# A change to a kernel

A Trainium2 kernel in Tile. Each change is traced through the code before it is run; then its result is given, and at the end why.

## The inputs

From the reference program:

~~~python
D_MODEL = 2048
BATCH = 1
SEQ = 256
DEPTH = 1
DEC_BATCH = 8
DEC_SEQ = 4
PAST_LEN = 2048
PAGE_SIZE = 128
MIX_WIDTH = D_MODEL
GLA_WIDTH = MIX_WIDTH // 2
HGRN_WIDTH = MIX_WIDTH - GLA_WIDTH
GLA_HEADS = 4
GLA_DK = GLA_WIDTH // 2 // GLA_HEADS
GLA_DV = GLA_WIDTH // GLA_HEADS
GLA_RANK = 16
GLA_TAU = 16.0
HGRN_EXPAND = 128
HGRN_HEADS = HGRN_WIDTH // HGRN_EXPAND
HGRN_DI = HGRN_WIDTH // HGRN_HEADS
D_FF = ((8 * D_MODEL // 3 + 255) // 256) * 256
CHUNK = 64
EPS = 1e-6
IN_SIZES = (GLA_HEADS * GLA_DK,
            GLA_HEADS * GLA_DK,
            GLA_WIDTH,
            GLA_RANK,
            GLA_WIDTH,
            HGRN_HEADS * HGRN_EXPAND,
            HGRN_HEADS * HGRN_EXPAND,
            HGRN_WIDTH,
            HGRN_WIDTH)
IN_WIDTH = sum(IN_SIZES)
kernel_name = "hymba_gla_hgrn2_macaron_step"
_drawn_inputs = setup_inputs
def setup_inputs(seed: int = 0) -> dict:
    key = jax.random.key(seed)
    ks = jax.random.split(key, 16)
    f32 = jnp.float32
    def nrm(k, shape, scale):
        return jax.random.normal(k, shape, f32) * scale
    return {
        "x_prompt": nrm(ks[0], (BATCH, SEQ, D_MODEL), 1.0),
        "x_sample": nrm(ks[1], (DEC_BATCH, DEC_SEQ, D_MODEL), 1.0),
        "state_gla": nrm(ks[2], (DEPTH, DEC_BATCH, GLA_HEADS, GLA_DK, GLA_DV), 1.0),
        "state_hgrn": nrm(ks[3], (DEPTH, DEC_BATCH, HGRN_HEADS, HGRN_EXPAND, HGRN_DI), 1.0),
        "norm_gains": 1.0 + nrm(ks[4], (DEPTH, 6, D_MODEL), 0.02),
        "ffn1_w_in": nrm(ks[5], (DEPTH, D_MODEL, 2 * D_FF), D_MODEL ** -0.5),
        "ffn1_w_out": nrm(ks[6], (DEPTH, D_FF, D_MODEL), D_FF ** -0.5),
        "ffn2_w_in": nrm(ks[7], (DEPTH, D_MODEL, 2 * D_FF), D_MODEL ** -0.5),
        "ffn2_w_out": nrm(ks[8], (DEPTH, D_FF, D_MODEL), D_FF ** -0.5),
        "mix_w_in": nrm(ks[9], (DEPTH, D_MODEL, IN_WIDTH), D_MODEL ** -0.5),
        "gla_w_gate_up": nrm(ks[10], (DEPTH, GLA_RANK, GLA_HEADS * GLA_DK), GLA_RANK ** -0.5),
        "gla_b_gate": nrm(ks[11], (DEPTH, GLA_HEADS * GLA_DK), 0.01),
        "gla_norm": 1.0 + nrm(ks[12], (DEPTH, GLA_DV), 0.02),
        "hgrn_gamma": nrm(ks[13], (DEPTH, HGRN_HEADS * HGRN_EXPAND), 0.1),
        "hgrn_norm": 1.0 + nrm(ks[14], (DEPTH, HGRN_DI), 0.02),
        "mix_w_out": nrm(ks[15], (DEPTH, MIX_WIDTH, D_MODEL), MIX_WIDTH ** -0.5),
    }
def setup_inputs(seed=0):
    import zlib
    import numpy as np
    out = dict(_drawn_inputs(seed))
    spreads = {}
    factors = {'gla_b_gate': 8.0, 'gla_norm': 5.893, 'hgrn_norm': 5.808}
    for name, (base, spread) in spreads.items():
        noise = np.random.default_rng([zlib.crc32(name.encode()), seed]).standard_normal(out[name].shape)
        drawn = base * np.exp(spread * noise) if base else spread * noise
        out[name] = __import__('jax').numpy.asarray(drawn.astype(out[name].dtype))
    for name, factor in factors.items():
        out[name] = (out[name] * factor).astype(out[name].dtype)
    return out
~~~

## The kernel

This version passes the check below. Parts that the changes do not touch are left out, as marked.

~~~python
import math
from contextlib import ExitStack
import concourse.bass as bass
import concourse.tile as tile
from concourse import mybir
from concourse.masks import make_identity
from concourse._compat import with_exitstack
F32 = mybir.dt.float32
F32R = mybir.dt.float32r
U8 = mybir.dt.uint8
AF = mybir.ActivationFunctionType
ALU = mybir.AluOpType
PSUM = bass.MemoryType.PSUM
P = 128
TP = 256
TS = 32
T = TP + TS
NB = 8
ST = 4
D = 2048
KT = D // P
DFF = 5632
CH = 512
NCH = DFF // CH
EPS = 1e-6
LEVELS = 8
QSCALE = 128.0 ** -0.5
RAW_BUFS = 3
# ... lines 29 to 35 stand in the diff
        self.tc, self.nc, self.rawp, self.hlp = tc, tc.nc, rawp, hlp
        self.srcs, self.raws, self.parts = [], {}, {}
        self.loaded = self.split = self.used = 0
        self.extra, self.extra_units = None, ()
        self.behind = None
    def begin_extra(self, pool, units):
        self.extra, self.extra_units = pool, units
    def add(self, src):
        self.srcs.append(src)
    def load_parts(self, queues):
        raw = self.rawp.tile([P, 1024], F32, name=f"raw{self.loaded}", tag="raw")
        self.raws[self.loaded] = raw
        self.loaded += 1
        for k, queue in enumerate(queues):
            queue.dma_start(raw[:, k * 512:(k + 1) * 512], self.srcs[0][:, k, :])
            yield
    def load(self):
        i, src = self.loaded, self.srcs[self.loaded]
        raw = self.rawp.tile([P, 1024], F32, name=f"raw{i}", tag="raw")
        if isinstance(src, list):
            for c, part in src:
                w = part.shape[2]
                self.nc.sync.dma_start(raw.rearrange("p (a b) -> p a b", b=512)[:, :, c:c + w], part)
        else:
            self.nc.sync.dma_start(raw.rearrange("p (a b) -> p a b", b=src.shape[2]), src)
        self.raws[i] = raw
        self.loaded += 1
    def fill(self):
        while self.loaded < min(len(self.srcs), self.split + RAW_BUFS):
            self.load()
    def part(self):
        for _ in self.pieces(1):
            pass
    def pieces(self, n):
        i = self.split
        raw = self.raws.pop(i)
        pool = self.extra if i in self.extra_units else self.hlp
        h = pool.tile([P, 1024], F32R, name=f"wh{i}", tag="wh")
        l = pool.tile([P, 1024], F32R, name=f"wl{i}", tag="wl")
        self.parts[i] = (h, l)
        self.split += 1
        for c in range(0, 1024, 1024 // n):
            c = slice(c, c + 1024 // n)
            if i + c.start == 0 and n > 1:
                i1 = self.nc.vector.tensor_copy(h[:, c], raw[:, c]).ins
            else:
                i1 = self.nc.scalar.activation(h[:, c], raw[:, c], AF.Copy).ins
            i2 = self.nc.vector.tensor_tensor(l[:, c], raw[:, c], h[:, c].bitcast(F32), op=ALU.subtract).ins
            yield i1, i2
    def room(self):
        more = self.split in self.extra_units
        held = sum((i in self.extra_units) == more for i in range(self.used, self.split))
        return held < (2 if more else HL_BUFS)
    def ahead(self, most=99):
        if self.behind is not None:
            behind, self.behind = self.behind, None
            with ExitStack() as es:
                for ins in behind:
                    es.enter_context(self.tc.issue_after(ins))
                self.ahead(most)
            return
        self.fill()
        while self.split < len(self.srcs) and self.room() and most:
            self.part()
            self.fill()
            most -= 1
    def next(self):
        if self.used >= self.split:
            self.ahead()
        p = self.parts.pop(self.used)
        self.used += 1
        return p
def trunk_kernel(tc, *args):
    with tc.tile_pool(name="guard", bufs=1) as pool:
        span = pool.tile([P, 2, 12], F32, name="span")
        over = pool.tile([1, 1], mybir.dt.int32, name="over")
        again = trunk(tc, *args, (span, over))
        with tc.If(again > 0, preferred_fallthrough_block=True, label="again"):
            trunk(tc, *args, None)
@with_exitstack
def trunk(ctx, tc, x_prompt, x_sample, state_gla, state_hgrn, norm_gains, f1_in, f1_out, f2_in, f2_out,
# ... lines 117 to 119 left out
    V, S, G, PE = nc.vector, nc.scalar, nc.gpsimd, nc.tensor
    blockwise = guard is not None
    span, over = guard or (None, None)
    const = ctx.enter_context(tc.tile_pool(name="const", bufs=1))
# ... lines 124 to 144 left out
        ins = S.activation(out, in_, func, **kw).ins
# ... lines 146 to 149 left out
        return mmp.tile([P, 512], F32, name=name, tag="mm")
    def auxtile(name):
        return aux.tile([P, 512], F32, name=name, tag="aux")
    W = Weights(tc, rawp, hlp)
    def block_units(w, col, k0, nk, width=512):
        per = 1024 // width
        for k in range(k0, k0 + nk, per):
            W.add(w[k * P:(k + per) * P, col:col + width].rearrange("(k p) c -> p k c", p=P))
    def pair_units(w, col0, col1, nk):
        for k in range(0, nk, 2):
            W.add([(256 * i, w[k * P:(k + 2) * P, c:c + 256].rearrange("(k p) c -> p k c", p=P))
                   for i, c in enumerate((col0, col1))])
    def ffn_ops():
        ops = [("in", 0, 1)]
        for c in range(1, NCH - 1):
            ops += [("in", c, 1), ("out", c - 1, 1)]
        return ops + [("in", NCH - 1, 1), ("out", NCH - 2, 2)]
    def ffn_units(w_in, w_out):
        for kind, c, n in ffn_ops():
            if kind == "in":
                block_units(w_in, c * CH, 0, KT)
                block_units(w_in, DFF + c * CH, 0, KT)
            else:
                for o in range(4):
                    block_units(w_out, o * 512, 4 * c, 4 * n)
    HORDER = [("hfq", 0), ("hi", 0), ("hfq", 1), ("hi", 1), ("hfq", 2), ("hfq", 3)]
    def wider(n):
        return {i for i in range(n - 44, n + 4) if i // 2 % 3 == (n + 2) // 2 % 3}
    ffn_units(f1_in[0], f1_out[0])
    mixer_start = len(W.srcs)
    mi = mix_in[0]
    for g in range(2):
        pair_units(mi, 256 * g, 512 + 256 * g, KT)
        block_units(mi, 1024 + 512 * g, 0, KT)
    for kind, g in HORDER:
        if kind == "hi":
            block_units(mi, 5136 + 512 * g, 0, KT)
        else:
            pair_units(mi, 4112 + 256 * g, 3088 + 256 * g, KT)
    for col in (2064, 2576, 6160, 6672):
        block_units(mi, col, 0, KT)
    for o in range(4):
        block_units(mix_out[0], o * 512, 0, KT)
    ffn2_start = len(W.srcs)
    ffn_units(f2_in[0], f2_out[0])
    ident = const.tile([P, P], F32, name="ident")
    make_identity(nc, ident)
    onesD = const.tile([P, P], F32, name="onesD")
    G.memset(onesD, 1.0 / D)
    epst = const.tile([P, 1], F32, name="epst")
    G.memset(epst, EPS)
    gate = const.tile([P, 3], F32, name="gate")
    prm = const.tile([P, 111], F32, name="prm")
    hg1 = const.tile([P, 2 * KT], F32, name="hg1")
    lb = const.tile([P, 8], F32, name="lb")
    omlb = const.tile([P, 8], F32, name="omlb")
    AHEAD = 4
    UPDATED = 8
    EARLY = 4
    x = [xpool.tile([P, T], F32, name=f"x{k}") for k in range(KT)]
    y = [xpool.tile([P, T], F32, name=f"y{k}") for k in range(KT)]
    xh = [xpool.tile([P, T], F32R, name=f"xh{k}") for k in range(KT)]
    xl = [xpool.tile([P, T], F32R, name=f"xl{k}") for k in range(KT)]
    rt = xpool.tile([P, T], F32, name="rt")
    rp = xpool.tile([P, T], F32, name="rp")
    acc = xpool.tile([P, T], F32, name="acc")
    def gain(i, k):
        return prm[:, i * KT + k:i * KT + k + 1]
    def split_to(parts, src, col):
        i1 = S.activation(parts[0], src, AF.Copy, scale=col).ins
        i2 = V.scalar_tensor_tensor(parts[1], src, col, parts[0].bitcast(F32), op0=ALU.mult, op1=ALU.subtract).ins
        return i1, i2
    def split_x(gi, k):
        return split_to((xh[k], xl[k]), x[k], gain(gi, k))
    first = ExitStack()
    ldp = first.enter_context(tc.tile_pool(name="ld", bufs=4, side="right"))
    stage = ldp.tile([96, P], F32, name="stage", bufs=1)
    stage2 = ldp.tile([P, P], F32, name="stage2", bufs=1)
    xins = [ldp.tile([P, 3, 512], F32, name=f"xin{s}", tag="xin") for s in range(4)]
    def load_prompt(c0, c1):
# ... lines 230 to 251 stand in the diff
    G.dma_start(stage2[12:14, :], gla_norm.rearrange("o (k p) -> (o k) p", p=P))
    G.dma_start(stage2[14:15, :], hgrn_norm)
    warm = auxtile("warm")
    for _ in range(WARM):
        last = PE.transpose(warm[:, 0:P], ident, ident).ins
# ... lines 257 to 263 stand in the diff
        for t in range(2):
            PE.transpose(tp[:, t * P:(t + 1) * P], xins[s][:, t, c], ident)
        first.last = PE.transpose(tp[:, TP:TP + P], xins[s][:, 2, c], ident).ins
        if k == 0:
            i1, i2 = split_to((xh[k], xl[k]), tp[:, 0:T], gain(0, k))
            return S.activation(x[k], tp[:, 0:T], AF.Copy).ins, i2
        if k < 4:
            V.tensor_copy(x[k], tp[:, 0:T])
            return split_to((xh[k], xl[k]), tp[:, 0:T], gain(0, k))
        if k % 2:
            S.activation(x[k], tp[:, 0:T], AF.Copy)
# ... lines 275 to 281 stand in the diff
                es.enter_context(tc.issue_after(i))
            chain["pin"] = f(*args)
    pieces = W.pieces(2)
    after((), lambda: next(pieces))
    after((), x_tile, 0)
    with tc.issue_after(first.last):
        for _ in range(WARM // 4):
            PE.transpose(warm[:, 0:P], ident, ident)
    made = []
# ... lines 291 to 297 stand in the diff
            pieces = W.pieces(2)
# ... lines 299 to 306 stand in the diff
    def prm2():
# ... lines 308 to 315 stand in the diff
        V.tensor_tensor(lb, gam, lb, op=ALU.subtract)
        act(lb, lb, AF.Exp)
        V.reciprocal(omlb, lb)
        V.tensor_tensor(omlb, lb, omlb, op=ALU.mult)
        V.tensor_tensor(lb, omlb, omlb, op=ALU.subtract)
        V.tensor_scalar(omlb, lb, -1.0, 1.0, op0=ALU.mult, op1=ALU.add)
    def sq_add(src, k, pool=0, late=KT, n=KT):
        sq = acc if k == 0 else sqp.tile([P, T], F32, name="sq", tag="sq")
        if k < late:
            ins = S.activation(sq, src, AF.Square).ins
        else:
            ins = V.tensor_tensor(sq, src, src, op=ALU.mult).ins
        if 0 < k < n:
            (G if k < pool else V).tensor_tensor(acc, acc, sq, op=ALU.add)
        return sq, ins
    def mean_cols(ms, parts, c0, c1, start):
        for i, part in enumerate(parts):
            for t, toks in enumerate(part):
                ins = PE.matmul(ms[:, c0 + t:c0 + t + 1], toks, onesD[:, 0:1], start=start and i + t == 0,
                                stop=i == len(parts) - 1, skip_group_check=True).ins
        rc = colp.tile([P, c1 - c0], F32, name="rc", tag="rc")
        act(rc, ms[:, c0:c1], AF.Sqrt, bias=epst)
        V.reciprocal(rc, rc)
        return rc, ins
    def spread(rc, name):
        ps = auxtile(name)
        for t in range(3):
            eye = ident if t < 2 else ident[:, P - TS:P]
            PE.matmul(ps[:, t * P:min(t * P + P, T)], rc[:, t:t + 1].broadcast_to([P, P]), eye, start=t == 0,
                      stop=True, skip_group_check=True)
        return ps
    def rstd(dst, parts, name):
        ms = auxtile(name)
        for i, part in enumerate(parts):
            PE.matmul(ms[:, 0:T], onesD, part, start=i == 0, stop=i == len(parts) - 1)
        act(dst, ms[:, 0:T], AF.Sqrt, bias=epst)
        return V.reciprocal(dst, dst).ins
    class PreNorm:
        def __init__(self, name, update, ahead, made=None):
            self.name, self.update, self.ahead, self.late, self.made = name, update, ahead, [], made
        def tick0(self, k):
            if k + self.ahead < KT:
                self.split = self.update(k + self.ahead)
        def tick1(self, k):
            if k < 8:
                with tc.issue_after(self.split[0]), tc.issue_after(self.split[1]):
                    for j in (2 * k, 2 * k + 1):
                        sq_add(x[j], j)
            if k == 9:
                ins = rstd(rt, (acc,), self.name)
                behind = [G.memset(gate[:, 0:1], 0.0).ins, V.tensor_copy(gate[:, 1:2], epst).ins,
                          S.activation(gate[:, 2:3], epst, AF.Copy).ins]
                with ExitStack() as es:
                    for i in behind:
                        order(i, ins)
                        es.enter_context(tc.issue_after(i))
                    for f in self.late:
                        f()
    class Fill:
        def __init__(self, pool, name, gains, gnext):
            self.gnext, self.name = gnext, name
            self.gains = pool.tile([P, EARLY], F32, name=f"{name}g")
            V.tensor_tensor(self.gains, gains[:, 0:EARLY], prm[:, gnext * KT:gnext * KT + EARLY], op=ALU.mult)
            self.tiles = [[[pool.tile([P, T], F32R, name=f"{name}{n}{p}{k}") for p in "hl"] for k in range(EARLY)]
                          for n in "xy"]
        def old(self):
            for k in range(EARLY):
                split_to(self.tiles[0][k], x[k], gain(self.gnext, k))
        def new(self, k):
            if k < EARLY:
                split_to(self.tiles[1][k], y[k], self.gains[:, k:k + 1])
        def products(self, mm, ps):
            self.ps = auxtile(self.name)
            n = 0
            for dst, parts in ((ps, self.tiles[0]), (self.ps[:, 0:T], self.tiles[1])):
                for k in range(EARLY):
                    for ready in mm(dst, k, parts[k], dst is not ps and k == EARLY - 1):
                        with ExitStack() as es:
                            if n >= 2:
                                es.enter_context(tc.issue_after(self.mean))
                            ready()
                        n += 1
                        if n == 8:
                            self.go()
        def scaled(self):
            self.sum = sqp.tile([P, T], F32, name="fsum", tag="pn")
            S.activation(self.sum, self.ps[:, 0:T], AF.Copy)
            V.tensor_tensor(self.sum, self.sum, self.scale[:, 0:T], op=ALU.mult)
        def total(self, ps):
            V.tensor_tensor(self.sum, self.sum, ps, op=ALU.add)
            return self.sum
    def post_norm(gcol, gnext, lasts, name, fill):
        parts = [[sq[:, c:c + P] for c in (0, P, T - P)] for sq in (acc, *(sq for sq, _ in lasts))]
        rc, fill.mean = mean_cols(auxtile(name), parts, 0, 3, True)
        with tc.issue_after(lasts[-1][1]):
            W.ahead(1)
        def update(k):
            V.tensor_tensor(y[k], y[k], fill.scale[:, 0:T], op=ALU.mult)
            ins = V.scalar_tensor_tensor(x[k], y[k], gcol(k), x[k], op0=ALU.mult, op1=ALU.add).ins
            return *split_x(gnext, k), ins
        def go():
            fill.scale = spread(rc, name + "s")
            for k in range(UPDATED):
                with ExitStack() as es:
                    if k == 1:
                        es.enter_context(tc.issue_after(ins[2]))
                    ins = update(k)
                if k == AHEAD:
                    W.behind = ins[:1]
        fill.go = go
        return update
    def block(name, nk, rhs, evac, width=512, tick=None, tail=1, hold=False, most=99, fill=None, made=None):
        nf, per = width // P, 1024 // width
        nu = nk // per
        ps = [mmtile(f"{name}_{f}") for f in range(nf)]
        ws = [W.next() for _ in range(EARLY // per)] if fill else []
        def mm3(dst, w, f, k, parts, start, stop):
            c = (k % per) * width + f * P
# ... lines 434 to 441 stand in the diff
                        made.append(ins)
        if fill:
            fill.products(lambda dst, k, parts, stop: mm3(dst, ws[k // per], 0, k, parts, k == 0, stop), ps[0][:, 0:T])
        for u in range(nu - tail):
            w = ws.pop(0) if ws else W.next()
            for k in range(u * per, (u + 1) * per):
                for f in range(nf):
                    mm(w, f, k)
                if tick is not None:
                    tick(k)
            W.ahead(most)
            if fill and u == 5:
                fill.scaled()
        ws = [W.next() for _ in range(tail)]
        for f in range(nf):
            for k in range((nu - tail) * per, nk):
                mm(ws[k // per - (nu - tail)], f, k)
            evac(f, fill.total(ps[f][:, 0:T]) if fill and f == 0 else ps[f][:, 0:T])
        for k in range((nu - tail) * per, nk):
            if tick is not None:
                tick(k)
        if not hold:
            W.ahead()
    def xrhs(k):
        return xh[k], xl[k]
    def ffn(tag, gcol, gnext, pn, before, fill=None):
        final = gnext is None
        border = []
        with ExitStack() as pools:
            fp = pools.enter_context(tc.tile_pool(name=f"ffn{tag}", bufs=2))
            hid, final_tiles = {}, []
            def do_in(c):
                hh = fp.tile([P, 4, T], F32R, name=f"hh{tag}_{c}", tag="hh")
                hl = fp.tile([P, 4, T], F32R, name=f"hl{tag}_{c}", tag="hl")
                hid[c] = (hh, hl)
                gs = []
                def gate(g):
                    def run():
                        V.tensor_tensor(g, g, rt, op=ALU.mult)
                        act(g, g, AF.Silu)
                    return run
                def ev_gate(f, ps):
                    g = fp.tile([P, T], F32, name="g", tag="g", bufs=6)
                    gs.append(g)
                    if c == 0:
                        V.tensor_copy(g, ps)
                        pn.late.append(gate(g))
                    else:
                        V.tensor_tensor(g, ps, rt, op=ALU.mult)
                        act(g, g, AF.Silu)
                def ev_up(f, ps):
                    u = fp.tile([P, T], F32, name="u", tag="u", bufs=3)
                    V.tensor_tensor(u, ps, rt, op=ALU.mult)
                    V.tensor_tensor(u, u, gs[f], op=ALU.mult)
                    S.activation(hh[:, f, :], u, AF.Copy)
                    V.tensor_tensor(hl[:, f, :], u, hh[:, f, :].bitcast(F32), op=ALU.subtract)
                if c == 0:
                    block(f"gate{tag}_0", KT, xrhs, ev_gate, tick=pn.tick0, most=1 if final else 99, fill=fill,
                          made=pn.made)
                    before.close()
                    if not final:
                        border.append(Border(mixer_start, hg1, gnext))
                else:
                    block(f"gate{tag}_{c}", KT, xrhs, ev_gate)
                if final and c == 0:
                    last_pool()
                block(f"up{tag}_{c}", KT, xrhs, ev_up, tick=pn.tick1 if c == 0 else None)
            lasts, zs = [], []
            def last_pool():
                zp = pools.enter_context(tc.tile_pool(name="last", bufs=1, side="right", reuse_waits="tile"))
                for n, w in (("z", D), ("x", X_EARLY * P)):
                    final_tiles.append((zp.tile([P, 2, w], F32, name=f"{n}T"), zp.tile([P, D // 4], F32, name=f"{n}S"),
                                        zp.tile([P, 4, P], F32, name=f"{n}g")))
            def by_token(src, k, dst, _, group):
                tp = auxtile("tp_f")
                for t in range(2):
                    PE.transpose(tp[:, t * P:(t + 1) * P], src[:, t * P:(t + 1) * P], ident)
                S.activation(dst[:, :, k * P:(k + 1) * P], tp[:, 0:TP].rearrange("p (t c) -> p t c", c=P), AF.Copy)
            def samples(j, _, dst, group):
                tp = auxtile("tp_s")
                PE.transpose(tp[:, 0:P], group[:, j, :], ident)
                S.activation(dst[:, j * P:(j + 1) * P], tp[:, 0:P], AF.Copy)
            def do_out(c, n):
# ... lines 525 to 528 left out
                if end:
                    act_set(AF.Sqrt)
                    if not final:
                        border[0].fill.old()
                for o in range(4):
                    def ev(f, ps):
# ... lines 535 to 539 left out
                        if end:
# ... lines 541 to 544 left out
                            if not final:
                                border[0].fill.new(k)
# ... lines 547 to 574 left out
        return post_norm(gcol, gnext, lasts, f"post{tag}", border[0].fill), border[0]
    def finish(last, rest, zt, xt):
        (zT, zS, _), (xT, xS, _) = zt, xt
        ms = auxtile("postf")
        rc, _ = mean_cols(ms, [[sq[:, t * P:(t + 1) * P] for t in range(2)] for sq in (acc, last)], 0, 2, True)
        four = []
        for sq in (acc, last):
# ... lines 582 to 610 left out
        with tc.issue_after(scale(*banks.pop(0))):
# ... lines 612 to 616 left out
        V.scalar_tensor_tensor(zS, zS, rcs, xS, op0=ALU.mult, op1=ALU.add)
# ... lines 618 to 621 left out
    def mixer(pn, border):
        with ExitStack() as mx:
# ... lines 624 to 656 left out
            def block_masks():
                m = sp[0].tile([P, 3 * P], F32, name="mf", tag="Qv", bufs=1)
                G.memset(m, 1.0)
                for c in (0, 2 * P):
                    G.affine_select(m[:, c:c + P], m[:, c:c + P], pattern=[[1, P]], compare_op=ALU.is_ge, fill=0.0,
# ... lines 662 to 666 left out
                G.affine_select(m4, m4, pattern=[[-ST, NB], [0, ST]], compare_op=ALU.is_ge, fill=0.0, base=0,
                                channel_multiplier=1)
                G.affine_select(m4, m4, pattern=[[ST, NB], [1, ST]], compare_op=ALU.is_ge, fill=0.0, base=0,
# ... lines 670 to 676 left out
            def setup():
# ... lines 678 to 694 left out
                V.tensor_tensor(a32[:, :, 0:16], araw, prm[:, 2 * KT:3 * KT].unsqueeze(2).broadcast_to([P, KT, 16]),
# ... lines 696 to 707 left out
                V.tensor_scalar(hgain, prm[:, 108:111], -0.5, None, op0=ALU.mult)
# ... lines 709 to 726 left out
                return (gp.tile([P, 2, 512], F32, name=f"V{nm}", tag="V"), vs32[-1],
                        gp.tile([96, 512], F32R, name=f"Vs{nm}", tag="Vs"))
# ... lines 729 to 762 left out
            def scan(d, Vt, V32, Vs, gla, ytile0, s0, sp_out, ss_out):
# ... lines 764 to 896 left out
                def out(a):
                    vc = Vt[:, :, a * dv:(a + 1) * dv]
                    po, ss = auxtile("o"), auxtile("os")
                    for j in range(nv):
                        vj = vc[:, :, j * P:(j + 1) * P]
                        c0, c1, c2 = j * TP, j * TP + P, (j + 1) * TP
                        PE.matmul(po[:, c0:c1], vj[:, 0, :], Dg[:, 0, a, :], start=j == 0, stop=True, skip_group_check=True)
                        PE.matmul(po[:, c1:c2], vj[:, 0, :], X[:, a, :], start=False, stop=False, skip_group_check=True)
                        PE.matmul(po[:, c1:c2], vj[:, 1, :], Dg[:, 1, a, :], start=False, stop=True, skip_group_check=True)
                        c0 = TP + j * TS
                        PE.matmul(ss[:, c0:c0 + TS], V32[:, a * dv + j * P:a * dv + (j + 1) * P], Ds[:, a, :],
# ... lines 908 to 954 left out
                def inter_b(a):
                    for j in range(nv):
                        c0 = TP + j * TS
                        PE.matmul(pos[a][1][:, c0:c0 + TS], its[0][:, j * P:(j + 1) * P], sel, start=False, stop=True,
# ... lines 959 to 1264 left out
            def tick(k=None):
                due = list(later)
# ... lines 1267 to 1273 left out
            def step(k):
                if k is not None and gens and gens[0][2] and k < SCAN_LAG:
# ... lines 1276 to 1285 left out
            def ev_gla(d, first):
                def ev(f, ps):
                    dst = d["q"][:, f, :] if f < 2 else d["k"][:, f - 2, :]
                    scale = QSCALE if f < 2 else 1.0
                    if first:
# ... lines 1291 to 1301 left out
            def gla_decay(d, g):
                for f in range(2):
# ... lines 1304 to 1307 left out
                    V.tensor_scalar(z, zp[:, 0:T], prm[:, 96 + a:97 + a], None, op0=ALU.add)
# ... lines 1309 to 1332 left out
            for g in range(2):
                d = group_tiles(f"g{g}")
                block(f"qk{g}", KT, xrhs, ev_gla(d, g == 0), tick=tick if g else pn.tick0, most=99 if g else 1,
                      fill=None if g else border.fill)
# ... lines 1337 to 1350 left out
            for kind, g in HORDER:
# ... lines 1352 to 1359 left out
                for j in list(ds):
# ... lines 1361 to 1409 left out
        border = Border(ffn2_start, prm[:, 3 * KT:], 4)
        border.fill.old()
        for o in range(4):
            def ev(f, ps):
# ... lines 1414 to 1416 left out
                border.fill.new(k)
# ... lines 1418 to 1420 left out
        return post_norm(lambda k: gain(3, k), 4, lasts, "postm", border.fill), border
    class Border:
        def __init__(self, n, gains, gnext):
            self.pools = ExitStack()
            W.begin_extra(self.pools.enter_context(tc.tile_pool(name=f"hx{gnext}", bufs=2, side="right")), wider(n))
            self.fill = Fill(self.pools.enter_context(tc.tile_pool(name=f"fl{gnext}", bufs=1, side="right")),
                             f"fill{gnext}", gains, gnext)
    pn = PreNorm("pre1", turn, 0, made)
    pn.late.append(prm2)
    u, border = ffn(1, lambda k: hg1[:, k:k + 1], 2, pn, first)
# ... lines 1431 to 1433 left out
    ffn(2, lambda k: hg1[:, KT + k:KT + k + 1], None, PreNorm("pre3", u, UPDATED), border.pools, border.fill)
    return guard and nc.values_load(over[0:1, 0:1], min_val=0, max_val=1)
_INS = ["x_prompt", "x_sample", "state_gla", "state_hgrn", "norm_gains", "ffn1_w_in", "ffn1_w_out", "ffn2_w_in",
# ... lines 1437 to 1467 left out
~~~

## The check

Each version is built for the chip and then run in the instruction-level simulator with its race detector on. The run must end, and the outputs must be finite and agree with the reference within bounds. A version can fail by a data race, a semaphore race, a deadlock, NaN or inf, wrong values, a read of memory that it has not written, or a refusal by the build. The simulator fills memory that was never written with NaN and refuses most reads of bytes that still belong to an earlier tile. Tile gives a tile its slot at its first write; tiles of one tag take their slots in the order in which the code first writes them, while other ready work may be reordered; a deadlock over slots is found when the kernel is built.

## Change 1, to the kernel above

~~~diff
--- before.py
+++ after.py
@@ -29,7 +29,7 @@
 HL_BUFS = 4
 SCAN_LAG = 4
 X_EARLY = 8
-WARM = 12
+WARM = 10
 SPAN = 60.0
 class Weights:
     def __init__(self, tc, rawp, hlp):
@@ -230,22 +230,24 @@
         s = c0 // 512
         nc.sync.dma_start(xins[s][:, 0:2, c0 - s * 512:c1 - s * 512],
                           x_prompt[0, :, c0:c1].rearrange("(t p) c -> p t c", p=P))
-    def load_sample(s):
-        nc.sync.dma_start(xins[s][0:TS, 2, :], x_sample[:, :, s * 512:(s + 1) * 512].rearrange("b t c -> (b t) c"))
-    for xin in xins:
-        V.memset(xin[:, 2, :], 0.0)
+    def load_sample(c0, c1):
+        s = c0 // 512
+        V.memset(xins[s][:, 2, c0 - s * 512:c1 - s * 512], 0.0)
+        nc.sync.dma_start(xins[s][0:TS, 2, c0 - s * 512:c1 - s * 512],
+                          x_sample[:, :, c0:c1].rearrange("b t c -> (b t) c"))
     unit = W.load_parts((S, nc.sync))
     S.dma_start(stage, norm_gains.rearrange("o g (k p) -> (o g k) p", p=P))
     load_prompt(0, P)
     next(unit)
-    load_sample(0)
+    load_sample(0, P)
     load_prompt(P, 4 * P)
+    load_sample(P, 4 * P)
     next(unit)
     for s in range(1, 4):
         if s < RAW_BUFS:
             W.load()
         load_prompt(s * 512, (s + 1) * 512)
-        load_sample(s)
+        load_sample(s * 512, (s + 1) * 512)
     G.memset(stage2, 0.0)
     G.dma_start(stage2[0:4, :], gla_b.rearrange("o (k p) -> (o k) p", p=P))
     G.dma_start(stage2[4:12, :], hgrn_gamma.rearrange("o (k p) -> (o k) p", p=P))
@@ -257,7 +259,7 @@
     tp = auxtile("tp_prm")
     with tc.issue_after(last):
         PE.transpose(tp[:, 0:96], stage, ident[0:96, 0:96])
-    V.tensor_copy(prm[:, 0:96], tp[:, 0:96])
+    prm1 = V.tensor_copy(prm[:, 0:96], tp[:, 0:96]).ins
     def x_tile(k):
         s, c = k // 4, slice(k % 4 * P, (k % 4 + 1) * P)
         tp = auxtile(f"tp_x{k}")
@@ -275,7 +277,7 @@
         else:
             V.tensor_copy(x[k], tp[:, 0:T])
         return split_x(0, k)
-    chain = {"pin": ()}
+    chain = {"pin": (prm1,)}
     def after(ins, f, *args):
         with ExitStack() as es:
             for i in (*chain["pin"], *ins):
@@ -291,7 +293,6 @@
     def turn(k):
         nonlocal pieces
         if k == 0:
-            after(made[:1], x_tile, 1)
             after((), lambda: next(pieces))
             after(made[-1:], x_tile, 2)
         elif k == 1:
@@ -299,8 +300,12 @@
             after((), lambda: next(pieces))
             after(made[-1:], x_tile, 3)
             after((), lambda: next(pieces))
-            after(made[-1:], x_tile, 4)
             W.behind = chain["pin"]
+        elif k == 2:
+            after(made[-7:-6], x_tile, 4)
+            after(made[-1:], x_tile, 5)
+            V.tensor_scalar(hg1[:, 0:KT], prm[:, 16:32], 0.5, None, op0=ALU.mult)
+            V.tensor_scalar(hg1[:, KT:], prm[:, 80:96], 0.5, None, op0=ALU.mult)
         elif k + 3 < KT:
             after(made[-1:], x_tile, k + 3)
         return chain["pin"]
@@ -308,8 +313,6 @@
         tp = auxtile("tp_prm2")
         PE.transpose(tp[:, 0:P], stage2, ident)
         V.tensor_copy(prm[:, 96:111], tp[:, 0:15])
-    V.tensor_scalar(hg1[:, 0:KT], prm[:, 16:32], 0.5, None, op0=ALU.mult)
-    V.tensor_scalar(hg1[:, KT:], prm[:, 80:96], 0.5, None, op0=ALU.mult)
     def lower_bounds():
         gam = prm[:, 100:108]
         V.tensor_tensor(lb, gam, gam, op=ALU.max)
@@ -434,8 +437,17 @@
             yield lambda: PE.matmul(dst, w[0][:, c:c + P], parts[0], start=start, stop=False)
             yield lambda: PE.matmul(dst, w[0][:, c:c + P], parts[1], start=False, stop=False)
             yield lambda: PE.matmul(dst, w[1][:, c:c + P], parts[0], start=False, stop=stop)
+        def first_row(w):
+            rows = [list(mm3(ps[f][:, 0:T], w, f, 0, rhs(0), True, False)) for f in range(nf)]
+            made.extend(row[0]().ins for row in rows)
+            after(made[-1:], x_tile, 1)
+            with tc.issue_after(first.last):
+                made.extend(row[i]().ins for i in (1, 2) for row in rows)
         def mm(w, f, k):
-            if not fill or f or k >= EARLY:
+            if made is not None and k == 0:
+                if f == 0:
+                    first_row(w)
+            elif not fill or f or k >= EARLY:
                 for ready in mm3(ps[f][:, 0:T], w, f, k, rhs(k), k == 0, k == nk - 1):
                     ins = ready().ins
                     if made is not None:
~~~

### Trace

1. The diff, hunk by hunk.
 - `WARM` goes 12 to 10: fewer PE transposes into `warm` (tag "aux").
 - `load_sample` takes columns. It zeroes that slice of `xins[s][:, 2, :]` on V, then loads 32 partitions; the up-front memset loop goes, and slot 0 is loaded in two pieces.
 - `prm1` names the copy into `prm[:, 0:96]`, and `chain["pin"]` starts as `(prm1,)`.
 - `turn(0)` loses `x_tile 1`; `turn(1)` loses `x_tile 4`, so `W.behind` is another pin; `turn(2)` gains `x_tile 4` and the two `hg1` writes.
 - The old `hg1` writes are removed.
 - `block` gains `first_row`, used when `made is not None and k == 0`.

2. WARM. The first loop runs 10 times, so `last` is defined; `WARM // 4` is 2. All of them write `warm[:, 0:P]`, which nothing printed reads. No count depends on the number.

3. Are any zero rows of `xins` lost? The transpose reads `xins[s][:, 2, c]` on all 128 partitions. The slices are 0:128 and 128:512 for s = 0, and 0:512 for s = 1, 2, 3. In `load_sample(P, 4 * P)`, s = 128 // 512 = 0 and the slice is 128:512; in `load_sample(1536, 2048)`, s = 3 and the slice is 0:512. Each column of plane 2 is thus memset on 128 partitions, then partitions 0..31 are overwritten. The DMA follows the memset of the same bytes in program order, so Tile's tracked write-after-write orders V before the queue's transfer. Coverage is complete.

4. Does the first write of each `xin` move badly? It is now the prompt DMA to planes 0:2, in order s = 0, 1, 2, 3 on tag "xin" with four tiles and `bufs=4`. No slot waits. Planes 0:2 and plane 2 are disjoint, so `load_prompt` does not touch the memset bytes. The source `x_sample[:, :, c0:c1]` merges b (step 4·2048) with t (step 2048, count 4), a uniform row step, and the destination shape is [32, 128] or [32, 384]. Both sides agree. The sync queue waits on V's memsets, which depend on nothing later.

5. The pin `(prm1,)`. `after` iterates over `chain["pin"]`, so one element is accepted. Its first use puts the V copy and subtract of unit 0's first half behind `prm1`. `prm1` needs the `stage` DMA and the `tp_prm` transpose, which follows only warm transposes; none needs unit 0. The next pin is `(i1, i2)` from `pieces`. `tick1` indexes `self.split[0]` and `[1]`, so the pin returned last must be a pair: the last turn that changes it is k = 12, where `x_tile(15)` returns `split_x`'s pair. Nothing breaks there.

6. Are all sixteen x tiles made before they are read? Tile 0 comes before the block; 1 in `first_row`; 2 in `turn(0)`; 3 in `turn(1)`; 4 and 5 in `turn(2)`; then `elif k + 3 < KT` gives 6 at k = 3 up to 15 at k = 12. PreNorm's `ahead` is 0, so `turn(k)` runs after the matmuls of k. Tile 1 is traced before k = 1, tile 4 before k = 4, tile 5 before k = 5. Each is made once and before its reader.

7. Does `first_row` compute the same sums? `rows` holds four lists of three lambdas, from four separate `mm3` generators, each with its own `dst` and `c`; nf is 4. First come four products w[0]·xh[0] with `start=True`, one in each of ps[0..3], each tile `[P, 512]` F32 = 2048 bytes = one bank. Then i = 1 gives four xl products and i = 2 four w[1] products, all without start. The Trainium skill (PSUM) says that a `first_mm` clears the bits of the whole bank it writes on the quadrants written; here each bank holds one group, so interleaving clears no other group's bits. The `tp_x1` transposes between them go to an aux tile, and two live tiles never share a bank. With f = 1, 2, 3 at k = 0 `mm` does nothing, since the row covered them. No term is lost or doubled: 12 products.

8. Are the operands written first? `W.next()` pops unit 0, whose first `next(pieces)` filled h and l columns 0:512; k = 0 reads `c` = f·128 up to 512. Columns 512:1024 are written in `turn(0)`, before k = 1 reads 512 + f·128. `xh[0]` and `xl[0]` come from `x_tile 0`. Unit 1 (k = 2, 3) is split wholly in `turn(1)`.

9. Can the issue edges form a cycle? `x_tile 1`'s PE transposes follow the f = 3 high product. The eight others follow `first.last`, which by then is `x_tile 1`'s third transpose. The high products need `xh[0]` and the first half of unit 0; `x_tile 1` needs `ident`, `xins[0]` columns 128:256 and an aux slot. Tiles ahead of `tp_x1` are `warm`, `tp_prm` and `tp_x0`; the second warm loop follows `x_tile 0`, not 1, so each of the three is released without `x_tile 1`. The number of aux slots is in lines left out, yet with any number on which `tp_x0` obtains its slot while `warm` is live, `tp_x1` gets one. All edges run forward.

10. The slice `made[-7:-6]`. Each later product appends one entry, so after k = 2 the length is 12 + 12 + 12 = 36 and the slice is index 29: k = 2, f = 1, third product. It is one PE instruction, not empty. `x_tile 4` is free to go on PE amid k = 2's row; it writes `xh[4]`, `xl[4]`, `x[4]` and its own aux bank, none used by that row. `x_tile 5` follows `made[-1]`, index 35, and the pair returned by tile 4.

11. `W.behind` is now the pair of unit 1's second half. `W.ahead` after u = 0 has used = 1, split = 2, so units 2, 3, 4 may be split (held 1, 2, 3 under `HL_BUFS` 4). Unit 4 takes unit 0's slot and waits for k = 1's matmuls. Could that block `x_tile 4`, now traced later, on S or V? Only for a while: k = 1 needs tiles 0 and 1 and unit 0, all pinned earlier. No wait returns to tile 4.

12. `hg1` moved. Its printed readers are `Border(mixer_start, hg1, gnext)`, built after the gate block, and the `gcol` lambdas used later. `turn(2)` is traced inside that block. It reads `prm[:, 16:32]` and `80:96`, covered by `prm1`. The gate0 ticks before it read no `hg1`. Same operands, same engine, so legality is unchanged.

13. Names and the other callers. `after`, `x_tile` and `first` are set in `trunk` before `block` runs, and `block` has no local `first`. Other callers pass no `made`, or `None` from "pre3", so they take the `elif` with the old condition. The tail begins at k = 14, outside `first_row`. The second call of `trunk` rebuilds all of this.

14. Weighing: no place followed leads to a fault. The riskiest access is the split first row, with `x_tile 1` between its starts and its accumulations; `ps = [mmtile(f"{name}_{f}") for f in range(nf)]` closes it, with one bank per group. The hidden aux count leaves a small remainder. The forecast is a pass.

Verdict before the run: it passes the check (chance of passing: 90 in 100).

### Result

The version passed the check.

## Why change 1 passed

A near version read memory that it had not written, or went out of bounds:

~~~text
RuntimeError: Attempt to read data for sbuf tensor hg1_95 (id: 13) accessed memory that's uninitialized
~~~

From that version to this one:

~~~diff
--- before.py
+++ after.py
@@ -301,6 +301,10 @@
             after(made[-1:], x_tile, 3)
             after((), lambda: next(pieces))
-            after(made[-1:], x_tile, 4)
             W.behind = chain["pin"]
+        elif k == 2:
+            after(made[-7:-6], x_tile, 4)
+            after(made[-1:], x_tile, 5)
+            V.tensor_scalar(hg1[:, 0:KT], prm[:, 16:32], 0.5, None, op0=ALU.mult)
+            V.tensor_scalar(hg1[:, KT:], prm[:, 80:96], 0.5, None, op0=ALU.mult)
         elif k + 3 < KT:
             after(made[-1:], x_tile, k + 3)
@@ -310,6 +314,4 @@
         PE.transpose(tp[:, 0:P], stage2, ident)
         V.tensor_copy(prm[:, 96:111], tp[:, 0:15])
-        V.tensor_scalar(hg1[:, 0:KT], prm[:, 16:32], 0.5, None, op0=ALU.mult)
-        V.tensor_scalar(hg1[:, KT:], prm[:, 80:96], 0.5, None, op0=ALU.mult)
     def lower_bounds():
         gam = prm[:, 100:108]
~~~

The easiest place to break was the new home of the two `hg1` writes. The passing kernel wrote them at the body level of `trunk`, after `prm2`, so they were traced before any block ran. The change moves them into `turn` under `elif k == 2:`, which runs as a tick of the gate block.

Their first printed reader is `Fill`, which computes `V.tensor_tensor(self.gains, gains[:, 0:EARLY], ...)` at once when `border.append(Border(mixer_start, hg1, gnext))` runs. That line follows the gate block. Program order is therefore write, then read, and Tile adds the wait.

In the near version the writes stood inside `prm2`. `prm2` is only appended to `pn.late`, and `tick1` runs it at `k == 9` of the up block, after `Border` has read `hg1`. The message names exactly that tensor: `hg1_95`, uninitialized. It does not name the reading instruction; the `Fill` product is the only printed reader of `hg1` traced before `prm2` runs.

The deciding rule is one of program order: a dependency runs from a write to a read only if the write is traced first. The source `prm[:, 0:96]` is written by `prm1` earlier. `first_row` holds because each of its four groups has its own bank.

On a chip. No chip run of this version is shown, and a pass in the simulator leaves that open.

The trace in hindsight. The forecast was right. Step 12 decided it: it named `Border(mixer_start, hg1, gnext)` as the reader after the gate block and placed `turn(2)` inside that block.

Step 4 is false in a detail: "the destination shape is [32, 128] or [32, 384]". For s = 1, 2, 3 it is [32, 512].

The recount otherwise holds: index 29 of 36, k = 12 as the last turn that changes the pin, 12 products in the first row, units 2, 3, 4 ahead.

Step 9 left the aux slot count open and step 11 took the slot count of `hlp` from `HL_BUFS`; both pools are in lines left out. The build and run settle that neither deadlocks here.

To carry over. When one-time setup writes move into a tick or a late callback, find the first reader traced in program order, constructors included, and check that the callback's trip is traced before it.
